# A change to a kernel

A Trainium2 kernel in Tile. Each change is traced through the code before it is run; then its result is given, and at the end why.

## The inputs

From the reference program:

~~~python
D_MODEL = 1024
BATCH = 1
SEQ = 256
DEPTH = 2
GRID_W = 64
CTX_LEN = 256
N_EVEN = (DEPTH + 1) // 2
N_ODD = DEPTH // 2
HEAD_DIM = 64
MIX_WIDTH = D_MODEL
HALF_MIX = MIX_WIDTH // 2
Q_BLOCK = 128
ROPE_THETA = 10000.0
EPS = 1e-6
N_MOD = 6
LRU_WIDTH = HALF_MIX
LRU_BLOCKS = LRU_WIDTH // HEAD_DIM
LRU_BLOCK_SIZE = LRU_WIDTH // LRU_BLOCKS
LRU_CONV = 4
LRU_C = 8.0
GQA_Q_HEADS = HALF_MIX // HEAD_DIM
GQA_KV_HEADS = 2
AB_IN = 2 * LRU_WIDTH + (GQA_Q_HEADS + 2 * GQA_KV_HEADS) * HEAD_DIM
HY_WIDTH = HALF_MIX
HY_ORDER = 2
HY_CONV = 3
HY_BANDS = 16
HY_POS_DIM = 1 + 2 * HY_BANDS
HY_FILTER_HIDDEN = 64
HY_TARGET = 1e-2
HY_FAST_PCT = 0.3
HY_SLOW_PCT = 1.5
HY_MIN_DECAY = math.log(HY_TARGET) / HY_SLOW_PCT
HY_MAX_DECAY = math.log(HY_TARGET) / HY_FAST_PCT
HY_SHIFT = 0.05
MLA_HEADS = HALF_MIX // HEAD_DIM
MLA_Q_RANK = D_MODEL // 4
MLA_KV_RANK = D_MODEL // 8
MLA_NOPE = HEAD_DIM
MLA_ROPE = HEAD_DIM // 2
MLA_V = HEAD_DIM
MLA_QK = MLA_NOPE + MLA_ROPE
D_FF = 2816
~~~

The reference program's inputs, by name, type and shape:

~~~text
x: float32 [1, 256, 1024]
c: float32 [1, 1024]
ctx: float32 [1, 256, 1024]
c_ctx: float32 [1024]
mod_w: float32 [2, 1024, 6144]
mod_b: float32 [2, 6144]
norm1_g: float32 [2, 1024]
norm2_g: float32 [2, 1024]
ab_w_in: float32 [1, 1024, 1792]
ab_w_out: float32 [1, 1024, 1024]
lru_conv_w: float32 [1, 4, 512]
lru_conv_b: float32 [1, 512]
lru_w_a: float32 [1, 2, 8, 64, 64]
lru_b_a: float32 [1, 2, 8, 64]
lru_w_x: float32 [1, 2, 8, 64, 64]
lru_b_x: float32 [1, 2, 8, 64]
lru_lambda: float32 [1, 2, 512]
gqa_q_norm: float32 [1, 64]
gqa_k_norm: float32 [1, 64]
ffn_w1: float32 [1, 1024, 2816]
ffn_w3: float32 [1, 1024, 2816]
ffn_w2: float32 [1, 2816, 1024]
cd_w_in: float32 [1, 1024, 1952]
cd_w_out: float32 [1, 1024, 1024]
hy_conv_w: float32 [1, 3, 1536]
hy_conv_b: float32 [1, 1536]
hy_filt_w1: float32 [1, 33, 64]
hy_filt_b1: float32 [1, 64]
hy_filt_w2: float32 [1, 64, 64]
hy_filt_b2: float32 [1, 64]
hy_filt_w3: float32 [1, 64, 2048]
hy_sin_freq: float32 [1, 64]
hy_skip: float32 [1, 2, 512]
mla_q_a_norm: float32 [1, 256]
mla_q_b: float32 [1, 256, 768]
mla_kv_a_norm: float32 [1, 128]
mla_kv_b: float32 [1, 128, 1024]
mla_q_norm: float32 [1, 96]
mla_k_norm: float32 [1, 96]
moe_router: float32 [1, 1024, 8]
moe_w1: float32 [1, 8, 1024, 3584]
moe_w3: float32 [1, 8, 1024, 3584]
moe_w2: float32 [1, 8, 3584, 1024]
~~~

## The kernel

This version passes the check below. Parts that the changes do not touch are left out, as marked.

~~~python
import math
from contextlib import ExitStack
import numpy as np
import concourse.bass as bass
import concourse.tile as tile
from concourse import mybir
from concourse.masks import make_identity
F32 = mybir.dt.float32
F32R = mybir.dt.float32r
I32 = mybir.dt.int32
U32 = mybir.dt.uint32
AF = mybir.ActivationFunctionType
OP = mybir.AluOpType
# ... lines 14 to 16 left out
KD = 8
S = 256
T = 512
W = 2048
DFF = 2816
NE = 8
# ... lines 23 to 46 left out
def _packs():
    where, count = {}, {}
    for n, bl in BLOCKS.items():
        for e in range(NE if n[:3] == 'moe' else 1):
# ... lines 51 to 56 left out
def host_arrays(inp):
# ... lines 58 to 63 left out
    a['par'] = np.ascontiguousarray(np.concatenate([g[n].reshape(-1, 128) for n, _ in _COLS], 0).T)
# ... lines 65 to 84 left out
    for (n, cols), m in COUNT.items():
        a[f'{n}_{cols}'] = np.empty((m * 128, cols), f)
    for (n, e, c0, w, k0, k1), ((_, cols), i) in WHERE.items():
        src = (g[n][0][e] if n[:3] == 'moe' else g[n][0])[k0 * 128:k1 * 128, c0:c0 + w]
        a[f'{n}_{cols}'][i * 128:(i + 1) * 128].reshape(128, k1 - k0, w)[:] = src.reshape(k1 - k0, 128, w).transpose(1, 0, 2)
# ... lines 90 to 97 left out
    cm, sm = angles(32)
    rope = np.concatenate([cg, sg, cm, sm], 1).astype(f)
    a['rope'] = np.ascontiguousarray(rope.reshape(2, 128, 96).transpose(1, 0, 2)).reshape(128, 192)
    t = np.arange(S, dtype=f)[:, None]
    tn = t / f(S - 1)
    bands = np.linspace(1e-4, 15, 16, dtype=f)
    ang = (f(2.0 * math.pi) * t * bands / f(S)).astype(f)
    z = np.concatenate([tn, np.cos(ang), -np.sin(ang)], -1).astype(f)
    zt = np.zeros((64, S), f)
    zt[:33] = z.T
    a['zt'] = zt
    dl = np.abs(np.linspace(math.log(1e-2) / 1.5, math.log(1e-2) / 0.3, 512, dtype=f))
    a['win'] = (np.exp(-tn * dl) + f(0.05)).astype(f)
    th = 2.0 * math.pi * (np.arange(S)[None, :] + 0.5) / 512.0 * np.arange(S)[:, None]
    c, s = np.cos(th).astype(f), np.sin(th).astype(f)
    a['dft'] = np.stack([m.reshape(2, 128, S).transpose(1, 0, 2) for m in (c, s, c.T, s.T)], 1).reshape(128, 2048).copy()
    return a
def program(tc, a, out):
    nc = tc.nc
    V, A, P, TE = nc.vector, nc.scalar, nc.gpsimd, nc.tensor
    uid = [0]
    def nm(s):
        uid[0] += 1
        return f"{s}_{uid[0]}"
    ctx = ExitStack()
    top = ctx.enter_context(tc.tile_pool(name="top", bufs=1))
    wp = ctx.enter_context(tc.tile_pool(name="wp", bufs=1))
    nw = ctx.enter_context(tc.tile_pool(name="nw", bufs=2))
    ps = ctx.enter_context(tc.tile_pool(name="ps", bufs=1, space=PSUM))
# ... lines 127 to 133 stand in the diff
        return ps.tile([128, 2, 512], F32, name=nm("p2"), tag="s2", bufs=2)
    class Halves:
        def __init__(self, tiles, rows, c):
            self.rows = -(-rows // len(tiles))
# ... lines 138 to 143 stand in the diff
            self.done = 0
        def want(self, src, n, split=True, shape=None):
            self.todo.append((src, n, split, shape))
        def pair(self, n):
            return [[wp.tile([128, W // 2], F32R, name=nm(tag), tag=tag, bufs=2 * NH) for _ in range(n)] for tag in ("whi", "wlo")]
        def load(self, r):
            src, n, split, shape = self.todo[self.pos[0]]
            src = src() if callable(src) else src
            if len(r.shape) == 3:
                nc.sync.dma_start(r, src.rearrange("p (j c) -> p j c", c=S))
            elif self.pos[0] >= len(self.todo) - TAIL[0]:
                v, w = [x.rearrange("p (j c) -> p j c", j=shape[0]) for x in (r[:, :n], src)]
                for j in range(shape[0]):
                    nc.sync.dma_start(v[:, j], w[:, j])
            else:
                nc.sync.dma_start(r[:, :n], src)
            self.raw[self.pos[0]] = r
            self.pos[0] += 1
        def load_to(self, j):
            while self.pos[0] <= min(j, len(self.todo) - 1) and self.slots is None:
                self.load(wp.tile([128, W], F32, name=nm("raw"), tag="raw", bufs=NR))
        def fill(self):
            self.lows()
            while self.slots and self.pos[0] < len(self.todo):
                make, held, until = self.slots[0]
                if until is not None and self.pos[0] > until:
                    self.slots.pop(0)
                elif held >= self.pos[1] or (held >= self.done and not self.todo[held][2]):
                    return
                else:
                    self.slots.pop(0)
                    self.slots.append([make, self.pos[0], until])
                    self.load(make())
        def split_to(self, j, lows=True):
            while self.pos[1] <= min(j, len(self.todo) - 1):
                i = self.pos[1]
                self.load_to(i)
                self.fill()
                src, n, split, shape = self.todo[i]
                r = self.raw.pop(i)
                if split:
                    hn = n // min(shape[0], 2)
                    hi, lo = self.other.pop(i, lambda: self.pair(n // hn))()
                    def part(x, a, b):
                        return x[:, a:b] if len(x.shape) == 2 else x[:, a // S:b // S, :]
                    def like(x):
                        return x if len(r.shape) == 2 else x.rearrange("p (j c) -> p j c", c=S)
                    m = TAIL[1].get(len(self.todo) - i, 1)
                    for q in [(a, b) for b in range(m) for a in range(n // hn)]:
                        a, b = q[1] * hn // m, (q[1] + 1) * hn // m
                        h, l = [like(x[q[0]][:, a:b]) for x in (hi, lo)]
                        c = part(r, q[0] * hn + a, q[0] * hn + b)
                        x = A.activation(h, c, AF.Copy)
                        if self.pin:
                            tc.keep_in_program_order(x)
                        self.rest.append((l, c, h, P if (len(self.todo) - i, q[0] + 2 * q[1]) in TAIL[2] else self.low))
                    self.parts[i] = (hi, lo)
                else:
                    self.parts[i] = r
                self.pos[1] += 1
            if lows:
                self.lows()
        def lows(self):
            for l, r, h, low in self.rest:
                x = low.tensor_tensor(l, r, h.bitcast(F32), op=OP.subtract)
                if self.pin:
                    tc.keep_in_program_order(x)
            self.rest = []
        def take(self, la=None):
            la = LA if la is None else la
            i = self.pos[2]
            self.pos[2] += 1
            self.split_to(i + la)
            self.load_to(i + la + NR)
# ... lines 218 to 223 stand in the diff
    ws = Stream()
    want, take, load_to = ws.want, ws.take, ws.load_to
    def colblk(w, c0, n, k0=0, k1=8, e=0):
        (_, cols), i = WHERE[w, e, c0, n, k0, k1]
        return a[f'{w}_{cols}'][i * 128:(i + 1) * 128, :], cols, True, (k1 - k0, n)
    want(a['dft'], W, True, (8, 256))
    FLOW0 = 't + x0 dc t kv t t t t w0 x1 g0 t g1 k e1 t q0 e0 w1 r0 s0 q1 t s1 t B0 t t g3 g2 n0 + n1 F F F G2 L L V F t L V e2 F L V e3 V G3 F r2 L F F V L L L V s2 t F o0 s3 - gl V F L V V t F o1 F L V o2 t F L L V o3 t F t V t t F L L F L V V V t L V'.split()
    seen = set()
    for x in FLOW0:
        b = {'x0': 0, 'x1': 256, 'kv': 1536, 'q0': 1024, 'q1': 1280, 'G0': 512, 'G1': 512, 'G2': 768, 'G3': 768, 'B0': 512, 'B1': 768}.get(x)
        if b is not None and b not in seen:
            seen.add(b)
            want(*colblk('ab_w_in', b, 256))
    for c0 in range(0, 1024, 256):
        want(*colblk('ab_w_out', c0, 256))
    for m0, mn in FFN_PARTS:
        for b in range(mn // 2):
            want(*colblk('ffn_w1', (m0 + 2 * b) * 128, 256))
            want(*colblk('ffn_w3', (m0 + 2 * b) * 128, 256))
        for c0 in range(0, 1024, 256):
            want(*colblk('ffn_w2', c0, 256, m0, m0 + mn))
    for k0 in (0, 4):
        want(*colblk('cd_w_in', 1536, 416, k0, k0 + 4))
    FLOW = '+ l0 t t h0 h1 l1 t h2 l2 t h3 l3 Q2 h4 U Q3 h5 K0 K1 t t t K2 h6 K3 h7 t h8 h9 P h10 t h11 t t t D c a c c a a a c c a c c a a a a c c'.split()
    seen = set()
    for x in FLOW:
        b = x if x[0] != 'h' else f'h{int(x[1:]) // 2}'
        b = b[0] if b[0] in 'QKD' else b
        if b in seen:
            continue
        seen.add(b)
        if b[0] == 'h':
            want(*colblk('cd_w_in', 256 * int(b[1:]), 256))
        elif b == 'Q':
            want(*colblk('mla_q_b', 0, 768, 0, 2))
        elif b == 'K':
            want(*colblk('mla_kv_b', 0, 1024, 0, 1))
        elif b == 'D':
# ... lines 262 to 270 stand in the diff
                for fs in ([(0, 1), (2, 3), (4, 5), (6,)] if small else [(f,) for f in range(7)])]
    moe_w = {n: a[f'{n}_{W}'].rearrange("(e b p) c -> e b p c", e=NE, p=128) for n in ('moe_w1', 'moe_w3', 'moe_w2')}
    def moe_entries(st, units, static):
        def block(n, x, b, small, shape):
            def src():
                if x in static:
                    return moe_w[n][static[x], b]
                return moe_w[n][bass.ds(which[x], 1), b].rearrange("o p c -> (o p) c")
            st.want(src, W, not small, shape)
        for n in range(len(units) + 1):
            if n < len(units):
                x, small, fs = units[n][:3]
                for w in ('moe_w1', 'moe_w3'):
                    for k in range(2):
                        for f in fs:
                            block(w, x, 2 * f + k, small, (4, 512))
            if n:
                x, small, fs = units[n - 1][:3]
                for f in fs:
                    for k in range(2):
                        block('moe_w2', x, 2 * f + k, small, (2, 1024))
    UNITS = units_of(SEQ)
    moe_entries(ws, UNITS, {0: 0})
    par = top.tile([128, NCOL], F32, name="par")
    nc.sync.dma_start(par, a['par'])
    hx = ExitStack()
    mq = hx.enter_context(tc.tile_pool(name="mq", bufs=1))
    hp = hx.enter_context(tc.tile_pool(name="hp", bufs=8))
    fp = ExitStack()
    fpool = fp.enter_context(tc.tile_pool(name="fpool", bufs=1))
# ... lines 301 to 315 left out
    P.memset(ones, 1.0)
    epsb = top.tile([128, 1], F32, name="epsb")
    P.memset(epsb, EPS)
    sc = nw.tile([128, KD, 32], F32, name="sc", tag="sc", bufs=1)
    P.memset(sc, 0.0)
    A.activation(sc[:, :, 0], col('c', 0, 8), AF.Silu)
    A.activation(sc[:, :, 1], col('c_ctx', 0, 8), AF.Silu)
    modc = top.tile([128, 2, 2, 48], F32, name="modc")
    stg = nw.tile([128, 256], F32, name="stg", tag="stg", bufs=1)
# ... lines 325 to 338 left out
    def mod_load(j):
        while mst[0] <= min(j, mst[3] - 1):
            l, g, k = mods[mst[0]]
            pool, tag, b, half = (rings[mst[0] % len(rings)] + (0,))[:4]
            if half:
                if half == 1:
                    mwide[0] = pool.tile([128, W], F32, name=nm("rm"), tag=tag, bufs=b)
                r = mwide[0][:, (half - 1) * 1024:half * 1024]
# ... lines 347 to 351 left out
    def tick(n=1, end=True):
        for _ in range(n):
# ... lines 354 to 356 left out
            if k == 0:
                mst[2] = bank("t")
            r = mraw.pop(j)
            for i in range(4):
                TE.matmul(mst[2][32 * i:32 * i + 32, :256], sc[:, k, :], r[:, i * 256:(i + 1) * 256],
# ... lines 362 to 365 left out
    def tick_end():
        l, g, k = mods[mst[1] - 1]
        A.activation(stg, mst[2][:, :256], AF.Copy)
        q = mst[2][:, 256:]
        for b in range(2):
            TE.transpose(q[:, b * 128:(b + 1) * 128], stg[:, b * 128:(b + 1) * 128], ident)
# ... lines 372 to 382 left out
        return nw.tile([128, T], F32, name=nm("sa"), tag="sa", bufs=1)
    def norm_sq(sa, k, c0=0, c1=T):
        q = sa if k == 0 else nw.tile([128, T], F32, name=nm("sq"), tag="sq", bufs=3)
        A.activation(q[:, c0:c1], xT[:, k, c0:c1], AF.Square)
        if k:
            V.tensor_tensor(sa[:, c0:c1], sa[:, c0:c1], q[:, c0:c1], op=OP.add)
# ... lines 389 to 394 left out
    def rsqrt_dve(p, n, width):
# ... lines 396 to 398 left out
        V.tensor_scalar(y.bitcast(I32), x.bitcast(I32), -0.5, float(0x5f3759df), op0=OP.mult, op1=OP.add)
        for _ in range(3):
# ... lines 401 to 407 left out
    def busy(n, w, p):
        w = w.bitcast(F32)
        for _ in range(n // 3):
# ... lines 411 to 413 left out
    def norm_sums(sa):
        pc = bank()
        TE.matmul(pc, ones, sa, start=True, stop=True)
# ... lines 417 to 438 left out
    def hilo(hi, lo, src):
        A.activation(hi, src, AF.Copy)
        V.tensor_tensor(lo, src, hi.bitcast(F32), op=OP.subtract)
    def norm_apply(pb, l, n, k, hi, lo, s):
# ... lines 443 to 447 left out
        return lambda: V.scalar_tensor_tensor(lo, z, sh, hi.bitcast(F32), op0=OP.add, op1=OP.subtract)
# ... lines 449 to 455 left out
    def mm3(p, wh, wl, xh, xl, first, last):
        TE.matmul(p, wh, xh, start=first, stop=False)
        TE.matmul(p, wh, xl, start=False, stop=False)
        TE.matmul(p, wl, xh, start=False, stop=last)
# ... lines 460 to 464 left out
    rings[:] = [(fpool, "rm", 5)] * 5 + [(mq, "rm", 2)] * 2 + [(wp, "raw", NR, h) for h in (1, 2)] + [(wp, t, 2 * NH) for t in ("whi", "wlo") for _ in range(2)]
# ... lines 466 to 468 left out
    for hf in range(4):
        nc.sync.dma_start(xT[:, 2 * hf:2 * hf + 2], a['xt'][hf * 256:hf * 256 + 256].rearrange("(j p) t -> p j t", p=128))
# ... lines 471 to 475 left out
    def sin_layer(p, bcol):
# ... lines 477 to 480 left out
        V.tensor_scalar(n, n, 12582912.0, None, op0=OP.subtract)
        c1, c2 = 6.28125, 0.0019350051879882812
        c3 = 2.0 * math.pi - c1 - c2
        for c in (c1, c2, c3):
# ... lines 485 to 488 left out
    def filt(o):
# ... lines 490 to 496 left out
        P.memset(fil[0:1, 0, 1, :], 0.0)
# ... lines 498 to 501 left out
    def spectrum(o, im, fil):
        fh = fpool.tile([128, 2, 512], F32R, name=nm("fh"), tag="fh", bufs=2)
        fl = fpool.tile([128, 2, 512], F32R, name=nm("fl"), tag="fl", bufs=2)
        fs = fpool.tile([128, 2, 512], F32, name=nm("fs"), tag="fs", bufs=1)
        if im:
            V.tensor_tensor(fs, fil[:, :, 1, :], fil[:, :, 0, :], op=OP.subtract)
        else:
            (V if o else P).tensor_tensor(fs, fil[:, :, 1, :], fil[:, :, 0, :], op=OP.add)
        A.activation(fh, fs, AF.Copy)
        V.tensor_tensor(fl, fs, fh.bitcast(F32), op=OP.subtract)
# ... lines 512 to 525 left out
    def spectra0():
        for o in range(2):
            for im in range(2):
                for _ in spectrum(o, im, fils[o]):
# ... lines 530 to 533 left out
    BEGIN = 'M a t t b t t D A N t t t t s s s t t t s s B t s s t t s t t'.split()
    if BEGIN[0] == 'M':
        begin.enter_context(tc.manual_schedule(engines={mybir.EngineType.PE}))
    for x in BEGIN[1:]:
# ... lines 538 to 545 left out
        elif x in 'ab':
            p = bank()
# ... lines 548 to 564 left out
    for _ in quarters:
# ... lines 566 to 570 left out
    def cols_fm(evac, x, blocks=(0, 1)):
        for b in blocks:
            bh, bl = take()
            pp = [bank() for _ in range(2)]
# ... lines 575 to 585 left out
        V.tensor_tensor(e, lam, x, op=OP.min)
        A.activation(e, e, AF.Exp)
        V.tensor_scalar(s2, e, 2.0, None, op0=OP.add)
        V.reciprocal(r, s2)
        V.tensor_tensor(e, e, r, op=OP.mult)
        V.tensor_tensor(s2, e, e, op=OP.mult)
# ... lines 592 to 595 left out
        V.tensor_tensor(r, r, e, op=OP.mult)
        V.tensor_scalar(x, x, 0.0, None, op0=OP.max)
        V.scalar_tensor_tensor(nsp, r, 2.0, x, op0=OP.mult, op1=OP.add)
        V.tensor_scalar(nsp, nsp, 8.0, None, op0=OP.mult)
        V.tensor_scalar(nnsp, nsp, -1.0, None, op0=OP.mult)
    xr = mp.tile([128, 4, 2, 260], F32, name="xr", tag="xg")
    P.memset(xr[:, :, :, 0:2], 0.0)
    P.memset(xr[:, :, :, 258:260], 0.0)
# ... lines 604 to 624 left out
    def head_norm(p, nh, g):
# ... lines 626 to 638 left out
        for t in range(2, 4):
# ... lines 640 to 646 left out
            V.tensor_tensor(o1, o1, tm[0], op=OP.subtract)
# ... lines 648 to 651 left out
    def k_side(p):
        A.activation(vv, p[:, :, 128:], AF.Copy)
        kn = head_norm(p, 2, 64)
        for g in range(2):
            q = bank()
# ... lines 657 to 661 left out
    def q_side(p, b):
        qn = head_norm(p, 4, 0)
        for i in range(2):
            q = bank()
            for t in range(4):
                TE.transpose(q[:, t * 128:(t + 1) * 128], qn[t][:, 2 * i:2 * i + 2, :], ident)
            for s in range(2):
# ... lines 669 to 671 left out
                V.tensor_tensor(x[lo], q[hi], x[hi].bitcast(F32), op=OP.subtract)
# ... lines 673 to 681 left out
    def gates(m):
        for ty, dst in ((0, rr), (1, ii)):
            dst[m] = lw()
            for d in range(2):
                p = bank()
# ... lines 687 to 697 left out
        V.scalar_tensor_tensor(tt[m], a2, 1.0, tt[m], op0=OP.add, op1=OP.mult)
# ... lines 699 to 701 left out
    def scans(m):
        (P if m > 1 else V).tensor_tensor(ii[m], ii[m], tt[m], op=OP.mult)
        hf, hb = tt[m][:, 0, :], tt[m][:, 1, :]
        V.tensor_tensor_scan(hf, rr[m][:, 0, :], ii[m][:, 0, :], 0.0, op0=OP.mult, op1=OP.add)
        c0 = lambda t: t[m][:, 1, S - 1::-1]
        c1 = lambda t: t[m][:, 1, T - 1:S - 1:-1]
        V.tensor_tensor_scan(c0(tt), c0(rr), c0(ii), 0.0, op0=OP.mult, op1=OP.add)
        V.tensor_tensor_scan(c1(tt), c1(rr), c1(ii), hb[:, 0:1], op0=OP.mult, op1=OP.add)
        (P if m > 1 else V).tensor_tensor(u[:, m, :], hf, hb, op=OP.add)
# ... lines 711 to 716 left out
    def lru_out(m, gate):
        hf = u[:, m, :]
        P.tensor_tensor(hf, hf, gate[:, m, :], op=OP.mult)
        y[m] = (hp.tile([128, T], F32R, name=nm("hhi"), tag="hhi"), hp.tile([128, T], F32R, name=nm("hlo"), tag="hlo"))
        A.activation(y[m][0], hf, AF.Copy)
        P.tensor_tensor(y[m][1], hf, y[m][0].bitcast(F32), op=OP.subtract)
# ... lines 723 to 729 left out
    def gate_cols(m):
# ... lines 731 to 735 left out
        p = bank("t")
# ... lines 737 to 753 left out
        V.tensor_scalar(nmx, nmx, scale, None, op0=OP.mult)
# ... lines 755 to 761 left out
    def flip(pe, nk, pool):
        pt = pool()
        for s in range(2):
            p = bank()
# ... lines 766 to 777 left out
    def attention(its, keys, scores, scale, pool, last):
# ... lines 779 to 785 left out
        def values(n):
            po[0] = last(n, its[n], pt.pop(n), po[0])
        po = [None]
        def rest():
# ... lines 790 to 798 left out
        return front, turn, values, rest
    its = [(pr, qt) for pr in range(4) for qt in range(4)]
    keys0 = lambda qt: 2 if qt < 2 else 4
    def last0(n, i, pt, po):
        pr, qt = i
        if qt == 0:
            po = bank()
# ... lines 806 to 810 left out
    front, turn, values, _ = attention(its, keys0, scores, 0.125, w4, last0)
    pq, cnt = {}, {'F': 0, 'L': 0, 'V': 0}
    for x in FLOW0:
# ... lines 814 to 827 left out
        elif x in '+-':
            ws.low = P if x == '+' else V
# ... lines 830 to 879 left out
    ws.low = V
    pn = norm_begin()
    ws.other[ws.pos[2] + 5] = lambda: [[x[:, :1024], x[:, 1024:]] for x in [wide(t).rearrange("p a b -> p (a b)") for t in ("ah", "al")]]
# ... lines 883 to 897 left out
    first = [take(0), take(0)]
    h = []
    for m0, mn in FFN_PARTS:
        act = []
        for b in range(mn // 2):
            if m0 + b == 0:
                p1, p3 = [bank(), bank()], bank2()
                h.append(norm_pair(pb, 0, 1, 0))
                for k in range(KD):
                    if k + 1 < KD:
                        h.append(norm_pair(pb, 0, 1, k + 1))
                    for (bh, bl), pq in zip(first, (p1, (p3[:, 0, :], p3[:, 1, :]))):
# ... lines 910 to 912 left out
                ws.split_to(ws.pos[2])
                order.close()
            else:
                bh, bl = take()
                p1 = [bank(), bank()]
# ... lines 918 to 923 left out
            for m in range(2):
                c = slice(m * 128, m * 128 + 128)
                s = ap.tile([128, T], F32, name=nm("fs"), tag="fs", bufs=2)
# ... lines 927 to 938 left out
        for b in range(4):
            bh, bl = take()
            for m in range(2):
                c = slice(m * 128, m * 128 + 128)
                d = 2 * b + m
                p = bank()
# ... lines 945 to 963 left out
    hl_p = ctx.enter_context(tc.tile_pool(name="hl_p", bufs=1))
# ... lines 965 to 978 left out
    pz2 = [bank2() for _ in range(2)]
    pz = [pz2[t // 2][:, t % 2, :] for t in range(4)]
    norm_mix(0)
    for k in range(KD):
# ... lines 983 to 986 left out
        if k == 3:
            ws.split_to(ws.pos[2])
# ... lines 989 to 993 left out
    ws.split_to(ws.pos[2])
# ... lines 995 to 1014 left out
    def rotate(o1, o2, x1, x2, c1, s2, s1, c2, shape):
        tm = lp.tile([128, 2, 8, 16], F32, name=nm("tm"), tag="rt", bufs=1)
        ta, tb = [tm[:, i, :shape] if shape > 1 else tm[:, i, 0] for i in range(2)]
        V.tensor_tensor(ta, x2, s2, op=OP.mult)
        V.tensor_tensor(tb, x1, s1, op=OP.mult)
        V.tensor_tensor(o1, x1, c1, op=OP.mult)
        V.tensor_tensor(o2, x2, c2, op=OP.mult)
        V.tensor_tensor(o1, o1, ta, op=OP.subtract)
        V.tensor_tensor(o2, o2, tb, op=OP.add)
    def low(t):
# ... lines 1025 to 1043 left out
        pt = bank()
# ... lines 1045 to 1051 left out
    def heads_T(x, dst, t, g):
        for hf in range(2):
            p = bank()
            for i in range(4):
                TE.transpose(p[:96, i * 128:(i + 1) * 128], x[:, 4 * hf + i, :], ident)
            o = dst[:96, 4 * hf:4 * hf + 4, t * 128:(t + 1) * 128]
# ... lines 1058 to 1100 left out
    def hy(j):
# ... lines 1102 to 1105 left out
        p = bank()
# ... lines 1107 to 1112 left out
    def tok_major(x, evac):
        for t in range(2):
            p = bank()
# ... lines 1116 to 1119 left out
    def spectra(o, fc, u):
        hs = cp.tile([128, 2, 512], F32, name=nm("hs"), tag="zc", bufs=2)
        nc.gpsimd.dma_start(hs, hsd[:, o, :, fc])
        pr, pi = bank(), bank()
# ... lines 1124 to 1130 left out
        V.tensor_tensor(t1, t1, t2, op=OP.add)
        V.tensor_tensor(t3, pi, hs[:, 0, :], op=OP.mult)
        V.tensor_tensor(t4, pr, hs[:, 1, :], op=OP.mult)
        V.tensor_tensor(t3, t3, t4, op=OP.subtract)
# ... lines 1135 to 1141 left out
    def inverse(o, fc, res, yy):
        for q, (ph, pl) in enumerate(res):
            ih, il = dft[0][:, 4 + 2 * q + fc, :], dft[1][:, 4 + 2 * q + fc, :]
            first, last = fc == 0 and q == 0, fc == 1 and q == 1
            if o == 0:
                for t in range(2):
                    c = slice(t * 128, t * 128 + 128)
                    mm3(yy[:, t, :], ih[:, c], il[:, c], ph, pl, first, last)
            else:
                for m in range(4):
                    c = slice(m * 128, m * 128 + 128)
                    d = yy[:, m // 2, (m % 2) * S:(m % 2) * S + S]
                    st = first and m % 2 == 0
                    TE.matmul(d, ph[:, c], ih, start=st, stop=False, skip_group_check=True)
                    TE.matmul(d, ph[:, c], il, start=False, stop=False, skip_group_check=True)
                    TE.matmul(d, pl[:, c], ih, start=False, stop=last, skip_group_check=True)
# ... lines 1158 to 1187 left out
    def last1(n, i, pt, po):
        pr, qt = i
        if qt == 0:
            po = bank()
# ... lines 1192 to 1199 left out
    front, _, _, rest = attention(its, lambda qt: 4, scores1, 96.0 ** -0.5, w4, last1)
    first_u, fronts, dft, bw, attn = [], 0, [], {}, rest()
    for x in FLOW:
        k, n = x[0], int(x[1:] or 0)
        if x in '+-':
            ws.low = P if x == '+' else V
# ... lines 1206 to 1211 left out
        elif k == 'D':
# ... lines 1213 to 1215 left out
            V.tensor_tensor(dft[1], draw.rearrange("p (j c) -> p j c", j=8), dft[0].bitcast(F32), op=OP.subtract)
# ... lines 1217 to 1219 left out
        elif k == 'P':
# ... lines 1221 to 1232 left out
    for _ in hyc:
        pass
    cx.close()
    ws.low = V
    er = ctx.enter_context(tc.tile_pool(name="er", bufs=1, reuse_waits="tile", side="right"))
    n0 = ws.pos[2] + 4
    def slot_wp():
        return wp.tile([128, W], F32, name=nm("raw"), tag="raw", bufs=NR)
    def slot_ep():
        return er.tile([128, W], F32, name=nm("raw"), tag="raw", bufs=NE_)
    def spare(pool, tag):
        return lambda: pool.tile([128, W], F32, name=nm("raw"), tag=tag, bufs=1)
    ws.slots = ([[spare(hl_p, "r2"), -1, None]] + [[slot_ep, -1, None] for _ in range(NE_)] + [[spare(er, "y"), -1, n0 + LY]]
                + [[slot_wp, ws.pos[0] - i, None] for i in (2, 1)])
    ws.fill()
    for _ in attn:
        pass
    l1.close()
    ep = ctx.enter_context(tc.tile_pool(name="ep", bufs=1, reuse_waits="tile"))
    mod_ring([(ep, t, 1, h) for t in ("h20", "h21", "r0", "r1") for h in (1, 2)], 96)
    h2T = ep.tile([128, KD, S], F32, name="h2T", tag="xe")
    ws.slots[0:0] = [[lambda: xT[:, :, 0:S], -1, n0 + LA_]]
    ws.fill()
    pn = norm_begin()
    for b in range(4):
        bh, bl = take(1 if b < 3 else 0)
        for m in range(2):
            d = 2 * b + m
            p = bank()
            for k in range(KD):
                c = slice(m * 128, m * 128 + 128)
                mm3(p[:, :S], bh[:, k, c], bl[:, k, c], y[k][0], y[k][1], k == 0, k == KD - 1)
            if d < KD - 1:
                resid1(1, 0, d, p[:, :S], 0)
                norm_sq(pn, d, S, T)
        if b == 2:
            ws.low = P
            ws.split_to(n0)
            ws.low = V
            warm_sqrt()
        if b == 2:
            ws.pin = True
    ws.slots[0:0] = [[spare(p, t), -1, None] for p, t in ((hl_p, "hl0"), (hl_p, "hl1"), (ep, "r0"), (ep, "r1"))]
    ws.fill()
    order = ExitStack()
    order.enter_context(tc.manual_schedule(engines=ENGINES))
    T0, T1, T2, TL, T3, T4 = 0, 2, 2, (0, 2), 1, 1
    q = nw.tile([128, T], F32, name=nm("sq"), tag="sq", bufs=3)
    resid1(1, 0, KD - 1, p[:, :S], 0)
    A.activation(q[:, S:], xT[:, KD - 1, S:], AF.Square)
    tick(T0, False)
    pc = bank2()
    for x in (pn, q):
        for t in range(2):
            TE.matmul(pc[:, 0, t:t + 1], x[:, S + t * 128:S + (t + 1) * 128], ones[:, 0:1], start=x is pn and t == 0, stop=x is q,
                      skip_group_check=True)
    rs = rsqrt(pc[:, 0, :2], 2, D)
    tick(T1, False)
    pb = pc[:, 1, :S]
    for t in range(2):
        dg = nw.tile([128, 128], F32, name=nm("dg"), tag="dg")
# ... lines 1294 to 1300 stand in the diff
    iot, tri = cst[:, :128], cst[:, 128:256]
    P.iota(iot, pattern=[[1, 128]], base=0, channel_multiplier=0, allow_small_or_imprecise_dtypes=True)
    P.memset(tri, 1.0)
    P.affine_select(tri, tri, pattern=[[1, 128]], compare_op=OP.is_gt, fill=0.0, base=0, channel_multiplier=-1)
    def h2_low(t, j):
        c = slice(j * 512, (j + 1) * 512)
        V.tensor_tensor(h2[1][:, t, c], pt[t][:, j, :], h2[0][:, t, c].bitcast(F32), op=OP.subtract)
    pl = bank()
    pt = [bank2() for _ in range(2)]
    for k in range(KD):
        z = nw.tile([128, S], F32, name=nm("xn"), tag="xn", bufs=4)
        V.tensor_tensor(z, xT[:, k, S:], pb, op=OP.mult)
        g, sh = gm[:, 1, 1, 0, k:k + 1], modc[:, 1, 0, 24 + k:25 + k]
        if k % 2:
            V.tensor_scalar(h2T[:, k, :], z, g, sh, op0=OP.mult, op1=OP.add)
        else:
            A.activation(h2T[:, k, :], z, AF.Identity, scale=g, bias=sh)
        TE.matmul(pl[:8, :S], rt[:, k, :], h2T[:, k, :], start=k == 0, stop=k == KD - 1)
        if k in TL:
            tick(1, False)
        if k == 3:
            h2 = [ep.tile([128, 2, D], F32R, name=f"h2_{i}", tag=f"h2{i}") for i in range(2)]
        if k % 4 == 3:
            if k > 4:
                lgT = nw.tile([128, S], F32, name="lgT", tag="sa", bufs=1)
                A.activation(lgT[:8, :], pl[:8, :S], AF.Copy)
            for t in range(2):
                for i in range(4):
                    TE.transpose(pt[t][:, k // 4, i * 128:(i + 1) * 128], h2T[:, k - 3 + i, t * 128:(t + 1) * 128], ident)
# ... lines 1330 to 1337 left out
    busy(B4, ww, pw)
# ... lines 1339 to 1346 left out
    tr1 = [nw.tile([128, 128], F32R, name=nm("tr1"), tag="dg") for _ in range(2)]
    for x, y in zip(tr1, (tri, ones)):
        A.activation(x, y, AF.Copy)
    V.tensor_copy(lg, pl[:, S:S + 16].rearrange("p (t e) -> p t e", t=2))
    for t in range(2):
        V.max(mx8[:, t, :], lg[:, t, :])
        V.max_index(ix8[:, t, :], mx8[:, t, :], lg[:, t, :])
    V.tensor_copy(ixf, ix8[:, :, 0:2])
    V.tensor_tensor(oh, iot[:, None, None, :8].to_broadcast([128, 2, 2, 8]), ixf[:, :, :, None].to_broadcast([128, 2, 2, 8]),
                    op=OP.is_equal)
    V.tensor_tensor(msk, oh[:, :, 0, :], oh[:, :, 1, :], op=OP.add)
    pp = bank()
    TE.matmul(pp[:, 0:8], tr1[0], msk[:, 0, :], start=True, stop=True)
    TE.matmul(pp[:, 8:16], tr1[0], msk[:, 1, :], start=True, stop=False)
    TE.matmul(pp[:, 8:16], tr1[1], msk[:, 0, :], start=False, stop=True)
    slot = ep.tile([128, 2, 8], F32, name="slot")
    V.tensor_scalar(slot, msk.bitcast(F32), -1e4, 1e4, op0=OP.mult, op1=OP.add)
    V.tensor_tensor(slot, pp[:, :16].rearrange("p (t e) -> p t e", t=2), slot, op=OP.add)
    cntf = ep.tile([128, 1], F32, name="cntf")
    cnti = ep.tile([128, 1], I32, name="cnti")
    free = [256]
    def small_tile(*shape):
        n = math.prod(shape)
        free[0] += n
        x = cst[:, free[0] - n:free[0]]
        return x.rearrange("p (a b) -> p a b", b=shape[-1]) if len(shape) == 2 else x
    key, kx8, kif, lim = [small_tile(8) for i in range(4)]
    ki8, kii = small_tile(8).bitcast(U32), small_tile(8).bitcast(I32)
    perm, io64 = small_tile(8, 8), small_tile(2, 64)
# ... lines 1376 to 1384 stand in the diff
    def gates():
        TE.matmul(pp[:, 16:24], tr1[1], msk[:, 0, :], start=True, stop=False)
        TE.matmul(pp[:, 16:24], tr1[1], msk[:, 1, :], start=False, stop=True)
        V.tensor_tensor(g2[:, :, 0:1], mx8[:, :, 1:2], mx8[:, :, 0:1], op=OP.subtract)
        A.activation(g2[:, :, 1:2], g2[:, :, 0:1], AF.Exp)
        V.tensor_scalar(g2[:, :, 2:3], g2[:, :, 1:2], 1.0, None, op0=OP.add)
        V.reciprocal(g2[:, :, 2:3], g2[:, :, 2:3])
        V.tensor_tensor(g2[:, :, 3:4], g2[:, :, 1:2], g2[:, :, 2:3], op=OP.mult)
        V.tensor_tensor(oh, oh, g2[:, :, 2:4, None].to_broadcast([128, 2, 2, 8]), op=OP.mult)
        V.tensor_tensor(gt, oh[:, :, 0, :], oh[:, :, 1, :], op=OP.add)
        off = iot[:, :8]
        V.scalar_tensor_tensor(key, pp[:, 16:24], 8.0, off, op0=OP.mult, op1=OP.add)
        V.tensor_scalar(key[:, 0:1], key[:, 0:1], 1e6, None, op0=OP.add)
        V.max(kx8, key)
        V.max_index(ki8, kx8, key)
        V.tensor_copy(kif, ki8)
        V.tensor_copy(kii, kif)
        V.tensor_tensor(perm, off[:, None, :].to_broadcast([128, 8, 8]), kif[:, :, None].to_broadcast([128, 8, 8]), op=OP.is_equal)
        for src, dst in ((slot, slots), (gt, gts)):
            V.tensor_tensor(prod, src[:, :, None, :].to_broadcast([128, 2, 8, 8]), perm[:, None].to_broadcast([128, 2, 8, 8]), op=OP.mult)
            V.tensor_reduce(dst, prod, axis=AX.X, op=OP.add)
        V.tensor_tensor(key, kx8, lim, op=OP.subtract)
        V.tensor_reduce(cntf, key, axis=AX.X, op=OP.max)
        V.tensor_scalar(cntf, cntf, 0.0, None, op0=OP.max)
        V.tensor_copy(cnti, cntf)
    def acc(t, j):
        return xT[:, 4 * t + 2 * j:4 * t + 2 * j + 2, 0:S]
    def halves(x):
        return x.rearrange("p (a b) -> p a b", a=2)
    m5 = ep.tile([128, D], F32, name="m5", tag="m5")
    def sums():
        for t in range(2):
            for j in range(2):
                p = bank()
# ... lines 1419 to 1421 left out
    def gate_cols():
        for j in range(2):
            p = bank()
# ... lines 1425 to 1429 left out
    def moe(st, units, slots, main):
        xe_q, st_q, ys = {}, {}, {}
        order_of = [u for u in units if u[3]]
        after = {u[0]: v for u, v in zip(order_of, order_of[1:])}
        end = units[-1][0]
        def pick(x, small, slots):
            sel = nw.tile([128, 2, 128], F32, name=nm("sel"), tag="xn", bufs=4)
            for t in range(2):
                V.tensor_scalar(sel[:, t, :], io64.rearrange("p a b -> p (a b)") if small else iot, slots[:, t, x:x + 1], None, op0=OP.is_equal)
            selr = nw.tile([128, 2, 128], F32R, name=nm("selr"), tag="xn", bufs=4)
            A.activation(selr, sel, AF.Copy)
            st_q[x] = sel, selr
        def gather(x, small):
            sel, selr = st_q[x]
            if small:
                xe = ep.tile([128, KD, 64], F32, name=nm("xs"), tag="xe")
                p = bank()
                for k in range(KD):
                    for i in range(2):
                        for t in range(2):
                            TE.matmul(p[:, k * 64:k * 64 + 64], h2[i][:, t, k * 128:(k + 1) * 128], selr[:, t, :64],
                                      start=i == 0 and t == 0, stop=i == 1 and t == 1)
                A.activation(xe, p.rearrange("p (k s) -> p k s", k=KD), AF.Copy)
            else:
                xe = ep.tile([128, 2, KD, 128], F32R, name=nm("xe"), tag="xe")
                xe = [xe[:, 0], xe[:, 1]]
                for i in range(2):
                    p = bank2()
                    for k in range(KD):
                        for t in range(2):
                            TE.matmul(p[:, k // 4, (k % 4) * 128:(k % 4) * 128 + 128], h2[i][:, t, k * 128:(k + 1) * 128],
# ... lines 1461 to 1467 stand in the diff
            A.activation(sT, p[:, :256].rearrange("p (t s) -> p t s", t=2), AF.Copy)
            xe_q[x], st_q[x] = xe, sT
# ... lines 1470 to 1475 stand in the diff
                n = 256 * len(fs)
                for hf in range(2):
# ... lines 1478 to 1486 stand in the diff
                bh, bl = st.take()
                xh, xl = [x[:, 4 * hf:4 * hf + 4, :] for x in xe_q[x]]
                for k in range(4):
                    TE.matmul(p, xh[:, k, :], bh[:, k, :], start=hf == 0 and k == 0, stop=False)
                    TE.matmul(p, xh[:, k, :], bl[:, k, :], start=False, stop=False)
                for k in range(4):
                    TE.matmul(p, xl[:, k, :], bh[:, k, :], start=False, stop=hf == 1 and k == 3)
            return p
        def tr(s, small, n):
            p = bank("t")
            for i in range(n):
                TE.transpose(p[:, i * 128:(i + 1) * 128], s[:, i * 128:(i + 1) * 128], ident)
            if small:
                at = ep.tile([128, 4, 128], F32, name=nm("ats"), tag="ath", bufs=1)
                A.activation(at[:, :n], p[:, :n * 128].rearrange("p (i s) -> p i s", i=n), AF.Copy)
                return at
            hi, lo = [ep.tile([128, 4, 128], F32R, name=nm(t), tag=t, bufs=1) for t in ("ath", "atl")]
            hilo(hi, lo, p.rearrange("p (i s) -> p i s", i=4))
            return hi, lo
        def down(x, small, fs, at, first, last):
            for hf in range(2 * len(fs)):
                if small:
                    w = st.take(0)
# ... lines 1510 to 1517 stand in the diff
                for i in range(2):
                    for j in range(2):
                        c = slice(j * 512, (j + 1) * 512)
                        mm3(ys[x][j], at[0][:, 2 * hf + i, :], at[1][:, 2 * hf + i, :], bh[:, i, c], bl[:, i, c],
                            first and hf == 0 and i == 0, last and hf == 1 and i == 1)
        def scatter(x, small, t, j):
            p = bank()
            if small:
                h = slice(64 * j, 64 * j + 64)
                TE.matmul(p, st_q[x][h, t, :], ys[x][h], start=True, stop=True)
            else:
                yh, yl = ys[x]
                TE.matmul(p, st_q[x][:, t, :], yh[:, j, :], start=True, stop=False)
                TE.matmul(p, st_q[x][:, t, :], yl[:, j, :], start=False, stop=True)
            V.scalar_tensor_tensor(acc(t, j), halves(p), (gt if main and x == 0 else gts)[:, t, x:x + 1], acc(t, j), op0=OP.mult, op1=OP.add)
            if x == end:
                nc.scalar.dma_start(halves(out[0, t * 128:(t + 1) * 128, j * 512:(j + 1) * 512]), acc(t, j))
        def evac(x, small):
            if small:
                z = nw.tile([128, T], F32, name=nm("zt"), tag="sq", bufs=3)
                for j in range(2):
                    h = slice(64 * j, 64 * j + 64)
                    V.tensor_tensor(z[h], ys[x][h], m5[h, j * 512:(j + 1) * 512], op=OP.mult)
                ys[x] = z
                return
            y = er.tile([128, 2, 2, 512], F32R, name=nm("y"), tag="y")
            yh, yl = y[:, 0], y[:, 1]
            for j in range(2):
                m = m5[:, j * 512:(j + 1) * 512]
                z = nw.tile([128, T], F32, name=nm("zt"), tag="sa", bufs=1)
                A.activation(z, ys[x][j], AF.Copy)
                P.tensor_tensor(z, z, m, op=OP.mult)
                hilo(yh[:, j, :], yl[:, j, :], z)
            ys[x] = (yh, yl)
        x0, small0 = units[0][:2]
        if not main:
            pick(x0, small0, slots)
            gather(x0, small0)
        else:
            for t in range(2):
                A.activation(h2[0][:, t, 512:], pt[t][:, 1, :], AF.Copy)
            pick(x0, small0, slot)
# ... lines 1560 to 1562 left out
            busy(B5, ww, pw)
            gather(x0, small0)
            ws.split_to(n0 + 1)
            gates()
            tick_end()
            order.close()
            ws.pin = False
        prev = None
        due = []
        for n in range(len(units) + 1):
            if n < len(units):
                x, small, fs, first, last = units[n]
                w = 256 * len(fs) if small else 512
                p1 = up(x, small, fs)
                s = nw.tile([128, 512], F32, name=nm("es"), tag="sq", bufs=3)
                A.activation(s[:, :w], p1[:, :w], AF.Silu)
            if n:
                at = tr(prev, units[n - 1][1], 2 * len(units[n - 1][2]) if units[n - 1][1] else 4)
            for _ in range(min(2 if n and units[n - 1][1] else 1, len(due))):
                scatter(*due.pop(0))
            if n < len(units):
                p3 = up(x, small, fs)
                V.tensor_tensor(s[:, :w], s[:, :w], p3[:, :w], op=OP.mult)
                if last and x in after:
                    gather(*after[x][:2])
            if n:
                px, psmall, pfs, pfirst, plast = units[n - 1]
                if pfirst:
                    p = bank2()
                    ys[px] = p[:, 0, :] if psmall else [p[:, 0, :], p[:, 1, :]]
                down(px, psmall, pfs, at, pfirst, plast)
                if plast:
# ... lines 1595 to 1605 stand in the diff
            prev = s if n < len(units) else None
        while due:
            scatter(*due.pop(0))
# ... lines 1609 to 1622 stand in the diff
    from concourse.bass_utils import run_bass_kernel_spmd
    nc = bacc.Bacc("TRN2", target_bir_lowering=False, num_devices=1)
    arrays, aps = {}, {}
    for n, x in host_arrays(inputs).items():
        arrays[f"in_{n}_dram"] = x
        aps[n] = nc.dram_tensor(f"in_{n}_dram", x.shape, mybir.dt.from_np(x.dtype), kind="ExternalInput").ap()
    out = nc.dram_tensor("out_0_dram", (1, S, D), F32, kind="ExternalOutput").ap()
    with tile.TileContext(nc, schedule_with_timeline_sim=True) as tc:
        program(tc, aps, out)
    r = run_bass_kernel_spmd(nc, [arrays], core_ids=[0])
    return r.results[0]["out_0_dram"]
~~~

## The check

Each version is built for the chip and then run in the instruction-level simulator with its race detector on. The run must end, and the outputs must be finite and agree with the reference within bounds. A version can fail by a data race, a semaphore race, a deadlock, NaN or inf, wrong values, a read of memory that it has not written, or a refusal by the build. The simulator fills memory that was never written with NaN and refuses most reads of bytes that still belong to an earlier tile. Tile gives a tile its slot at its first write; tiles of one tag take their slots in the order in which the code first writes them, while other ready work may be reordered; a deadlock over slots is found when the kernel is built.

## Change 1, to the kernel above

~~~diff
--- before.py
+++ after.py
@@ -127,7 +127,7 @@
     TAIL = (2, {1: 2, 2: 2}, {(1, 1), (2, 1), (3, 1), (4, 1)})
     NR, NH, LA = 2, 2, 1
     B4, B5 = 7, 3
-    LY, LA_, NE_ = 37, 40, 5
+    LY, LA_, NE_ = 83, 39, 5
     def bank(tag="m"):
         return ps.tile([128, 512], F32, name=nm("pm"), tag=tag, bufs=3 if tag == "m" else 1)
     def bank2():
@@ -138,6 +138,12 @@
             self.tiles = [t[:, :self.rows * c].rearrange("p (j c) -> p j c", j=self.rows) for t in tiles]
         def __getitem__(self, i):
             return self.tiles[i[1] // self.rows][i[0], i[1] % self.rows, i[2]]
+    class Strips:
+        def __init__(self, x, shape):
+            self.x, self.n = x, shape[1] // S
+        def __getitem__(self, i):
+            c0, c1, _ = i[2].indices(self.n * S)
+            return self.x[i[0], i[1] * self.n + c0 // S:i[1] * self.n + c1 // S, :]
     class Stream:
         def __init__(self):
             self.todo, self.raw, self.parts, self.pos, self.slots, self.rest, self.pin, self.other, self.low = [], {}, {}, [0, 0, 0], None, [], False, {}, V
@@ -218,6 +224,8 @@
             self.fill()
             src, n, split, shape = self.todo[i]
             p = self.parts.pop(i)
+            if not split and len(p.shape) == 3:
+                return Strips(p, shape)
             if not split:
                 return p[:, :n].rearrange("p (j c) -> p j c", j=shape[0]) if shape else p[:, :n]
             return tuple(Halves(t, *shape) for t in p)
@@ -262,9 +270,9 @@
             want(a['dft'], W, False)
     for c0 in range(0, 1024, 256):
         want(*colblk('cd_w_out', c0, 256))
-    CAP = (128, 64)
-    BIG = 4
-    SEQ = [(0, False), (4, True), (1, False), (5, True), (2, False), (6, True), (3, False), (7, True)]
+    BIG = 2
+    CAP = [64] + [128] * BIG + [64] * (7 - BIG)
+    SEQ = [(x, CAP[x] == 64) for x in (0, 3, 1, 4, 2, 5, 6, 7)]
     which = {}
     def units_of(seq):
         return [(x, small, fs, fs[0] == 0, fs[-1] == 6) for x, small in seq
@@ -1294,7 +1302,7 @@
         V.tensor_scalar(dg, ident, rs[:, t:t + 1], None, op0=OP.mult)
         TE.matmul(pb[:, t * 128:(t + 1) * 128], ones, dg, start=True, stop=True)
     tick(T2, False)
-    pw, ww = bank(), ws.parts[n0][0][0]
+    pw, ww = bank(), ws.parts[n0]
     rt = ep.tile([128, 8, 8], F32, name="rt")
     nc.gpsimd.dma_start(rt, a['router'].rearrange("p (k e) -> p k e", k=8))
     cst = nw.tile([128, NROW], F32, name="cst", tag="row", bufs=1)
@@ -1376,9 +1384,9 @@
     prod = small_tile(128).rearrange("p (a b c) -> p a b c", a=2, b=8)
     slots, gts = [small_tile(2, 8) for i in range(2)]
     P.iota(io64, pattern=[[0, 2], [1, 64]], base=0, channel_multiplier=0, allow_small_or_imprecise_dtypes=True)
-    P.memset(lim, 8.0 * CAP[1] + 7)
-    P.memset(lim[:, :BIG], 8.0 * CAP[0] + 7)
-    P.memset(lim[:, 0:1], 8.0 * CAP[0] + 1e6)
+    P.memset(lim, 8.0 * 64 + 7)
+    P.memset(lim[:, 1:BIG + 1], 8.0 * 128 + 7)
+    P.memset(lim[:, 0:1], 8.0 * 64 + 1e6)
     def which_experts(columns):
         for x in columns:
             which[x] = nc.sync.value_load(kii[0:1, x:x + 1], min_val=0, max_val=NE - 1)
@@ -1461,7 +1469,7 @@
                                       selr[:, t, :], start=t == 0, stop=t == 1)
                     src = p.rearrange("p b (k s) -> p (b k) s", k=4)
                     (V.tensor_copy(xe[i], src) if x == 0 and i else A.activation(xe[i], src, AF.Copy))
-            sT = nw.tile([128, 2, 128], F32 if small else F32R, name=nm("sT"), tag="stg" if small else "sc", bufs=1)
+            sT = nw.tile([128, 2, 128], F32 if small else F32R, name=nm("sT"), tag="stg" if small and x != x0 else "sc", bufs=1)
             p = bank()
             for t in range(2):
                 TE.transpose(p[:, t * 128:(t + 1) * 128], sel[:, t, :], ident)
@@ -1470,6 +1478,8 @@
         def used():
             st.done = st.pos[2]
             st.fill()
+        def mm64(o, x, w, start, stop):
+            TE.matmul(o if len(w.shape) == 2 else o.rearrange("p (a b) -> p a b", b=S), x, w, start=start, stop=stop)
         def up(x, small, fs):
             p = bank()
             if small:
@@ -1478,9 +1488,9 @@
                     w = [st.take(0) for _ in fs]
                     for k in range(4):
                         for j in range(2):
-                            TE.matmul(p[64 * j:64 * j + 64, :n], xe_q[x][:, 4 * hf + k, :],
-                                      w[j][:, k, :] if len(fs) > 1 else w[0][:, k, j * 256:j * 256 + 256],
-                                      start=hf == 0 and k == 0, stop=hf == 1 and k == 3)
+                            mm64(p[64 * j:64 * j + 64, :n], xe_q[x][:, 4 * hf + k, :],
+                                 w[j][:, k, :] if len(fs) > 1 else w[0][:, k, j * 256:j * 256 + 256],
+                                 hf == 0 and k == 0, hf == 1 and k == 3)
                     used()
                 return p
             for hf in range(2):
@@ -1510,8 +1520,8 @@
                     for i in range(2):
                         half, c = (hf // 2, 2 * (hf % 2) + i) if len(fs) > 1 else (hf, i)
                         for j in range(2):
-                            TE.matmul(ys[x][64 * j:64 * j + 64], at[:, c, 64 * half:64 * half + 64], w[:, i, j * 512:(j + 1) * 512],
-                                      start=first and hf == 0 and i == 0, stop=last and hf == 2 * len(fs) - 1 and i == 1)
+                            mm64(ys[x][64 * j:64 * j + 64], at[:, c, 64 * half:64 * half + 64], w[:, i, j * 512:(j + 1) * 512],
+                                 first and hf == 0 and i == 0, last and hf == 2 * len(fs) - 1 and i == 1)
                     used()
                     continue
                 bh, bl = st.take()
@@ -1595,11 +1605,10 @@
                     evac(px, psmall)
                     due += [(px, psmall, t, j) for t in range(2) for j in range(2)]
                 if main and px == 0:
-                    if pfs[0] == 1:
+                    if pfs[0] == 0:
                         gate_cols()
-                    if pfs[0] == 2:
                         which_experts(range(1, NE))
-                    if pfs[0] == 5:
+                    if pfs[0] == 4:
                         sums()
                 if (2 if psmall else 4) in pfs and px in after:
                     pick(*after[px][:2], slots)
@@ -1609,14 +1618,15 @@
     moe(ws, UNITS, slots, True)
     most = nc.values_load(cnti[0:1, 0:1], min_val=0, max_val=8 * S)
     with tc.If(most > 0):
-        V.tensor_scalar(slots[:, :, :BIG], slots[:, :, :BIG], float(CAP[0]), None, op0=OP.subtract)
-        V.tensor_scalar(slots[:, :, BIG:], slots[:, :, BIG:], float(CAP[1]), None, op0=OP.subtract)
-        st = Stream()
-        rest = units_of([(x, False) for x in range(NE)])
-        moe_entries(st, rest, {0: 0})
-        st.slots = [[slot_wp, -1, None] for _ in range(NR)] + [[slot_ep, -1, None] for _ in range(NE_)]
-        st.fill()
-        moe(st, rest, slots, False)
+        for columns, gone in ((range(NE), CAP), ([0], [128])):
+            for x in columns:
+                V.tensor_scalar(slots[:, :, x:x + 1], slots[:, :, x:x + 1], float(gone[x]), None, op0=OP.subtract)
+            st = Stream()
+            rest = units_of([(x, False) for x in columns])
+            moe_entries(st, rest, {0: 0})
+            st.slots = [[slot_wp, -1, None] for _ in range(NR)] + [[slot_ep, -1, None] for _ in range(NE_)]
+            st.fill()
+            moe(st, rest, slots, False)
     ctx.close()
 def kernel(**inputs):
     import concourse.bacc as bacc
~~~

### Trace

1. Hunks in order.
 - Constants: LY 37→83 bounds the `er` "y" spare, LA_ 40→39 bounds the `xT[:, :, 0:S]` spare.
 - `Strips`: an index view over a 3-D raw buffer.
 - `take`: returns `Strips` for an unsplit 3-D part.
 - CAP, BIG, SEQ: expert 0 becomes small (64), ranks 1 and 2 big, ranks 3 to 7 small.
 - `ww`: now the raw part n0.
 - `lim`: new capacity limits in `cst`.
 - `sT`: tag "sc" for a small x0.
 - `mm64` in `up` and `down`: reshapes the PSUM output for strips.
 - Triggers: `gate_cols` and `which_experts` at pfs[0]==0, `sums` at 4.
 - Fallback: two passes over slots, streams and `out`.

2. Entry numbering relative to n0. A small unit of two f takes 8 up entries and 4 down entries; (6,) takes 4 and 2. So n=0: 0..7; n=1: up 8..15, down 16..19; n=2: 20..27, 28..31; n=3: 32..35, 36..39; n=4: 40..47 (rank 3), 48..49; n=5..7 end at 81; n=8: big 82..85, then 86..87. `moe_entries` order (k outer, f inner) matches `w = [st.take(0) for _ in fs]`.

3. Slot rotation. The first `fill` places n0 in a 2-D buffer, either r2 or an `er` raw. With pos[0]=n0-1 at that point, r2 takes n0-1, er takes 0..4, y 5, xT 6, wp 7 and 8, r2 9, and hl0, hl1, r0, r1 take 10..13: 14 slots. The exact start depends on lines left out. Held indices stay ascending in the list, so `held >= self.done` blocks only on the oldest entry, and about 14 entries are always loaded before `raw.pop(i)`.

4. Does the xT spare outlive `sums`? It holds 6, 20, 34 and is dropped at the next head position, since pos[0] > n0+39. Even entry 39 would be read by `down` at n=3, and `sums()` follows that call (px==0, pfs[0]==4). Every spare read precedes the `acc` writes whatever the phase of the rotation. `scatter(0)` first runs at n=5, after `sums`.

5. Does the y spare collide with `evac`? The last allowed entry is 83, split at n=8. The first big expert is rank 1, units 8..14, and its `er.tile(... tag="y")` is written at n=15. Readers come first; no cycle.

6. `Strips` arithmetic. The load views the source as [128, 8, 256]. For shape (4,512), n=2: row k covers strips 2k and 2k+1. `w[j][:, k, :]` gives [128,2,256]; the output [64,512] rearranges to [64,2,256]. For fs=(6,) (entry 34 in this rotation), `j*256:j*256+256` gives one strip [128,1,256] against output [64,1,256]. For (2,1024), n=4, j*512 gives strips 2j and 2j+1. Both operands are F32 and the output stays in one bank. An unsplit 2-D part keeps the old path, and `not split and` guards the tuple.

7. `ww = ws.parts[n0]`: `ws.split_to(n0)` at b==2 sets parts[n0]=r, and nothing pops it before `moe`. It is 2-D by step 3, has 2048 columns against the former 1024, and `bitcast(F32)` on F32 keeps the shape. The matmul lines of `busy` are left out. `used()` cannot release it before the `busy` calls, which precede `up`.

8. Small x0 gather in the manual section. "m" has three banks: pw, pl, pp. pl is last read by `V.tensor_copy(lg, ...)`, pw is last used by `busy(B5, ww, pw)`, and pp stays for `gates`. The gather needs one bank for xs and one for the transposes; two are free. `io64` is written by `P.iota` before `pick`. "xe" follows h2T, whose readers all stand earlier.

9. sT tags. Would x0 in "stg" be held by `stg`, read later in `tick_end`? The `x != x0` test puts it in "sc", the tag x0 used already, and F32 is the same 1 KiB. Rank 1 writes "sc" at n=7; `scatter(0)` is at n=5 and 6.

10. Ranks 5, 6, 7 now follow one another in "stg" with one buffer. The sT(6) write is traced before the scatters of 5. Is that a deadlock? The order is open there (`order.close()`, pin False), and only `scatter(6)` needs sT(6), so the activation can move behind `scatter(5)`, holding one "m" bank while two circulate. The old fallback, built in every version, has the same pattern in "sc" for consecutive big experts. "sq" holds z(5) and two es tiles: three buffers, enough.

11. `which_experts` at n=1: `fill` has then reached about n0+34 (20+14), all static expert 0, while rank 3 starts at 40. So `which[3]` exists before its callable source runs. `value_load` waits for `kii` from `gates`, which depends on no later DMA. `gate_cols` comes before `evac(0)` at n=4, which reads m5. Its body is left out.

12. Limits: expert 0 gives 8c+1e6-(512+1e6), positive only above 64, exact in fp32. Others are positive only above their cap. The maximum, 8·256+7-519=1536, is under 2048. `lim[:, 1:3]` matches CAP.

13. Fallback coverage: pass one handles expert 0 at 64..191, big ranks at 128..255, small ranks at 64..191. Rank 3 has three others at least as large among 512 assignments, so at most 170. Pass two handles expert 0 at 192..255 by subtracting 128. Unselected entries near 1e4 never match. Each pass ends with `x == end` rewriting `out` from `acc`; the writes come from one queue, which alone does not order them, but they touch tracked tensors and Tile places the waits. The stream has no y spare, so `evac` is free.

14. Big entries after small: `take()` at 85 moves 86 without a split; `down` takes 86 and 87 with la=0. The TAIL entries still belong to rank 7's small w2.

15. Weighing: the riskiest new access is entry data in `xT[:, :, 0:S]` read through `Strips` before `sums` overwrites it, closed by `LA_` = 39 with the pfs[0]==4 trigger after `down`. Next is the "stg" reuse over ranks 5 to 7, closed by free ordering. The remaining doubt lies in the unseen bodies and in slot pressure. The forecast is a pass.

Verdict before the run: it passes the check (chance of passing: 82 in 100).

### Result

The version passed the check. It also gave the right result on a Trainium2 chip.

## Why change 1 passed

A near version deadlocked:

~~~text
DeadlockException: Deadlock detected!
Tile sT_1130_7035 (needed by I-7039, InstActivation from kernel.py::1476) is waiting for a slot of tag 'stg' of pool 'nw' (bufs=1); all of that tag's slots are held by stg_98.
Tile raw_1159_7205 (needed by I-7206, InstDMACopy from kernel.py::165) is waiting for a slot of tag 'y' of pool 'er' (bufs=1); all of that tag's slots are held by raw_1140_7108.
Tile raw_1171_7308 (needed by I-7309, InstDMACopy from kernel.py::165) is waiting for a slot of tag 'raw' of pool 'wp' (bufs=2); all of that tag's slots are held by raw_1141_7119, raw_1143_7131.
[cut]
~~~

From that version to this one:

~~~diff
--- before.py
+++ after.py
@@ -271,7 +271,7 @@
     for c0 in range(0, 1024, 256):
         want(*colblk('cd_w_out', c0, 256))
-    BIG = 3
+    BIG = 2
     CAP = [64] + [128] * BIG + [64] * (7 - BIG)
-    SEQ = [(x, CAP[x] == 64) for x in (0, 1, 4, 2, 5, 3, 6, 7)]
+    SEQ = [(x, CAP[x] == 64) for x in (0, 3, 1, 4, 2, 5, 6, 7)]
     which = {}
     def units_of(seq):
@@ -1470,5 +1470,5 @@
                     src = p.rearrange("p b (k s) -> p (b k) s", k=4)
                     (V.tensor_copy(xe[i], src) if x == 0 and i else A.activation(xe[i], src, AF.Copy))
-            sT = nw.tile([128, 2, 128], F32 if small else F32R, name=nm("sT"), tag="stg" if small else "sc", bufs=1)
+            sT = nw.tile([128, 2, 128], F32 if small else F32R, name=nm("sT"), tag="stg" if small and x != x0 else "sc", bufs=1)
             p = bank()
             for t in range(2):
~~~

The fragile place is the one-buffer "stg" slot in the ordered section. `stg` is allocated at the start, and `tick_end` still writes it with `A.activation(stg, mst[2][:, :256], AF.Copy)` and then transposes from it. The call sequence is `gather(x0, small0)`, `gates()`, `tick_end()`, `order.close()`. The change makes expert 0 small, so a plain `"stg" if small else "sc"` would put its `sT` into "stg". That activation needs the slot before `tick_end` has used `stg`, and the manual order lets nothing pass it.

The near version did this. Its message has `sT_1130_7035` waiting for tag 'stg' with `stg_98` as holder. The waits for 'y' and 'raw' are likely consequences: the held raw tiles have readers queued behind the stuck activation.

`tag="stg" if small and x != x0 else "sc"` sends the first `sT` to "sc", the tag that expert 0 used while it was big. The deciding rule, that a slot is given at first write and freed after its holder's last use, comes from the stated Tile behaviour and the message. BIG and SEQ differ too, but both orders start with small expert 0, and the first wait names the tag. Small experts 5, 6 and 7 do share "stg" in a row here. That is after `order.close()`, and the build accepted it.

The trace in hindsight. The forecast was right. Step 9 decided it: it asks whether x0's tile would be held by `stg` until `tick_end` and closes that with `x != x0`.

Step 13 is false at "three others at least as large": ranks 1 and 2 are only two others, since expert 0 is forced to rank 0. Its bound stands: three equal shares of 512 give 170, below 192.

Step 15 names the `xT` spare and ranks 5 to 7 as the leading risks; the near run broke at step 9's place.

Step 3's start of the rotation and step 7's view of `busy` rested on left-out lines. The result settles the slot pressure of steps 3, 8 and 10. Whether the check's inputs enter the fallback of step 13 is not shown.

To carry over. When a change moves a tile to another single-buffer tag inside a manually ordered section, look for later uses of that tag's current holder in the same section. A use that follows the new tile's first write on the same ordered engine deadlocks at build.
